# A change to a kernel

A Trainium2 kernel in raw Bass. Each change is traced through the code before it is run; then its result is given, and at the end why.

## The inputs

From the reference program:

~~~python
D_MODEL = 1024
BATCH = 1
SEQ = 256
DEPTH = 1
DEC_BATCH = 8
DEC_SEQ = 1
PAST_LEN = 2048
PAGE_SIZE = 128
DN_HEADS = 8
DN_DK = 128
DN_DV = 128
DN_KEY = DN_HEADS * DN_DK
DN_VAL = DN_HEADS * DN_DV
QKV_DIM = 2 * DN_KEY + DN_VAL
SHORT_CONV = 4
CHUNK = 64
CONF_DIM = D_MODEL
CONF_CONV = 31
N_EXPERTS = 32
TOP_K = 4
D_FF = D_MODEL
SWIGLU_LIMIT = 7.0
SWIGLU_ALPHA = 1.702
MOE_BLOCK = 64
NORM_EPS = 1e-6
IN_SPLITS = (QKV_DIM, QKV_DIM + DN_VAL, QKV_DIM + DN_VAL + DN_HEADS, QKV_DIM + DN_VAL + 2 * DN_HEADS,
             QKV_DIM + DN_VAL + 2 * DN_HEADS + 2 * CONF_DIM)
IN_DIM = QKV_DIM + DN_VAL + 2 * DN_HEADS + 2 * CONF_DIM + 2 * D_MODEL
kernel_name = 'hybrid_gdn_conformer_moe_decoder_step'
_drawn_inputs = setup_inputs
def setup_inputs(seed: int = 0) -> dict:
    key = jax.random.key(seed)
    ks = iter(jax.random.split(key, 40))
    def nrm(shape, s):
        return jax.random.normal(next(ks), shape, jnp.float32) * s
    def gain(shape):
        return 1.0 + nrm(shape, 0.05)
    D = D_MODEL
    return {
        'x_prompt': nrm((BATCH, SEQ, D), 1.0),
        'x_sample': nrm((DEC_BATCH, DEC_SEQ, D), 1.0),
        'c_prompt': nrm((BATCH, D), 1.0),
        'c_sample': nrm((DEC_BATCH, D), 1.0),
        'state_dn': nrm((DEPTH, DEC_BATCH, DN_HEADS, DN_DK, DN_DV), 0.1),
        'state_qkv_conv': nrm((DEPTH, DEC_BATCH, SHORT_CONV - 1, QKV_DIM), 1.0),
        'state_glu_conv': nrm((DEPTH, DEC_BATCH, CONF_CONV - 1, CONF_DIM), 0.5),
        'w_ada': nrm((DEPTH, D, 6 * D), 0.5 * D ** -0.5),
        'b_ada': nrm((DEPTH, 6 * D), 0.02),
        'g_pre_mix': gain((DEPTH, D)),
        'g_post_mix': gain((DEPTH, D)),
        'g_pre_ffn': gain((DEPTH, D)),
        'g_post_ffn': gain((DEPTH, D)),
        'w_in': nrm((DEPTH, D, IN_DIM), D ** -0.5),
        'w_qkv_conv': nrm((DEPTH, SHORT_CONV, QKV_DIM), SHORT_CONV ** -0.5),
        'a_log': jnp.log(jax.random.uniform(next(ks), (DEPTH, DN_HEADS), jnp.float32, 1.0, 16.0)),
        'dt_bias': nrm((DEPTH, DN_HEADS), 0.1),
        'g_dn_norm': gain((DEPTH, DN_DV)),
        'w_dw_conv': nrm((DEPTH, CONF_CONV, CONF_DIM), CONF_CONV ** -0.5),
        'b_dw_conv': nrm((DEPTH, CONF_DIM), 0.02),
        'g_ln_conv': gain((DEPTH, CONF_DIM)),
        'b_ln_conv': nrm((DEPTH, CONF_DIM), 0.02),
        'w_pw_conv': nrm((DEPTH, CONF_DIM, D), CONF_DIM ** -0.5),
        'b_pw_conv': nrm((DEPTH, D), 0.02),
        'w_out': nrm((DEPTH, D, D), D ** -0.5),
        'w_router': nrm((DEPTH, D, N_EXPERTS), D ** -0.5),
        'b_router': nrm((DEPTH, N_EXPERTS), 0.01),
        'w_gate_up': nrm((DEPTH, N_EXPERTS, D, 2 * D_FF), D ** -0.5),
        'b_gate_up': nrm((DEPTH, N_EXPERTS, 2 * D_FF), 0.02),
        'w_down': nrm((DEPTH, N_EXPERTS, D_FF, D), D_FF ** -0.5),
        'b_down': nrm((DEPTH, N_EXPERTS, D), 0.02),
    }
def setup_inputs(seed=0):
    import zlib
    import numpy as np
    out = dict(_drawn_inputs(seed))
    spreads = {}
    factors = {'g_post_ffn': 4.042,
     'b_ln_conv': 3.699,
     'b_pw_conv': 3.78,
     'b_router': 2.749,
     'b_gate_up': 8.0,
     'b_down': 8.0}
    for name, (base, spread) in spreads.items():
        noise = np.random.default_rng([zlib.crc32(name.encode()), seed]).standard_normal(out[name].shape)
        drawn = base * np.exp(spread * noise) if base else spread * noise
        out[name] = __import__('jax').numpy.asarray(drawn.astype(out[name].dtype))
    for name, factor in factors.items():
        out[name] = (out[name] * factor).astype(out[name].dtype)
    return out
~~~

## The kernel

This version passes the check below. Parts that the changes do not touch are left out, as marked.

~~~python
import concourse.bass as bass
from concourse import mybir
from contextlib import ExitStack
F32 = mybir.dt.float32
F32R = mybir.dt.float32r
BF16 = mybir.dt.bfloat16
I32 = mybir.dt.int32
ALU = mybir.AluOpType
ACT = mybir.ActivationFunctionType
AX = mybir.AxisListType
P = 128
D = 1024
KD = D // P
NPR = 256
NDE = 8
NT = NPR + NDE
H = 8
CH = 128
NC = NPR // CH
# ... lines 20 to 22 left out
E = 32
TOPK = 4
# ... lines 25 to 31 stand in the diff
NSTG = 6
LIMIT, ALPHA = 7.0, 1.702
# ... lines 34 to 36 left out
BW = 512
CPB = BW // P
RING = 4
# ... lines 40 to 71 left out
C_ADA1, C_QKV, C_Z, C_UV, C_UG, C_GCV, C_ADA2, C_GDN, C_PW, C_OUT = 0, 16, 40, 48, 56, 64, 72, 104, 112, 120
def build(nc, A, O):
    ctx = ExitStack()
    with ctx:
        def sb(name, shape, dt=F32):
            return ctx.enter_context(nc.sbuf_tensor(name, shape, dt))
        def sem(name):
            return ctx.enter_context(nc.semaphore(name))
# ... lines 80 to 85 left out
        hT = sb("hT", [P, KD, NT])
        qT = sb("qT", [P, KD, NT])
# ... lines 88 to 90 left out
        row = sb("row", [P, 2, NT])
        cg = sb("cg", [P, 4, KD, 1 + NDE])
        phase1 = ExitStack()
        def sb(name, shape, dt=F32):
            return phase1.enter_context(nc.sbuf_tensor(name, shape, dt))
# ... lines 96 to 99 left out
        gdnT = sb("gdnT", [P, KD, NT])
        cvT = sb("cvT", [P, KD, NT])
# ... lines 102 to 112 left out
        S = sb("S", [P, H, P])
# ... lines 114 to 124 left out
        stP = plain.enter_context(nc.sbuf_tensor("stP", [P, NSTG, UW], F32))
# ... lines 126 to 128 left out
        def sb(name, shape, dt=F32):
            return moe.enter_context(nc.sbuf_tensor(name, shape, dt))
# ... lines 131 to 133 left out
        G = sb("G", [P, UW])
        nl = hT[:, :, :].rearrange("p k n -> p (k n)")[:, 0:4 * KD * CAP].rearrange(
            "p (i k n) -> p i k n", i=4, n=CAP)
        Xg = sb("Xg", [CAP, D])
# ... lines 138 to 145 stand in the diff
        top8 = sb("top8", [P, 3, 8])
        s3 = sb("s3", [P, 4, 3])
# ... lines 148 to 150 left out
        rk = sb("rk", [P, 3, NTAB])
        tg = sb("tg", [P, 3, NTAB, 2])
        rowk = sb("rowk", [P, 3, TOPK])
        rowi = sb("rowi", [P, 3, TOPK], I32)
        tabi = sb("tabi", [CAP, NTAB], I32)
        tabg = sb("tabg", [P, NTAB])
# ... lines 157 to 160 left out
        GT = cg[0:E, :, :, :].rearrange("e a k n -> e (a k n)")[:, 0:NT]
        ss = sb("ss", [P, 3, 1])
        rs = sb("rs", [P, 3, 1])
        ps = ctx.enter_context(nc.psum_tensor("ps", [P, 8, 512], F32))
        def par(name):
            return pv[:, PV[name][0]:PV[name][1]]
        def con(name):
            return cv[:, CV[name][0]:CV[name][1]]
        ident, upper = con("ident"), con("upper")
        def cxc(name):
            return cx[:, CX[name][0]:CX[name][1]]
        wflat = work[:, :, :].rearrange("p a b -> p (a b)")
# ... lines 173 to 179 left out
        dmask = qT[0:H * NDE, :, :].rearrange("p k n -> p (k n)")[:, 0:4 * 512].rearrange("p (s n) -> p s n", s=4)
        Sd = wflat.rearrange("p (n v) -> p n v", v=P)
        gu_raw = ring[:, :, :, :].rearrange("p s k n -> p (s k n)").rearrange("p (u n) -> p u n", n=UW)
        dn_raw = work[:, :, :].rearrange("p (u a) n -> p u (a n)", a=2)
        raw = lambda i: gu_raw[:, i, :] if i < GU else dn_raw[:, i - GU, :]
        gu_low = ringL[:, :, :, :].rearrange("p s k n -> p (s k n)").rearrange("p (u n) -> p u n", n=UW)
        dn_low = workL[:, :, :].rearrange("p (u a) n -> p u (a n)", a=2)
# ... lines 187 to 194 stand in the diff
        fbt = [G[:, 0:D], G[:, D:2 * D], nl.rearrange("p i k n -> p (i k n)")[:, 0:D]]
        x1t = work[:, 3:6, :]
        g2t = gu_raw.rearrange("p u n -> p (u n)")[:, 12 * D:15 * D].rearrange("p (t n) -> p t n", n=D)
        sqt = stP[:, 2, 0:D]
        in_c, in_pv, in_cv, in_x, in_mix, in_x2, in_sd = (
            sem(n) for n in ("in_c", "in_pv", "in_cv", "in_x", "in_mix", "in_x2", "in_sd"))
        ring_in = [sem(f"ring_in{i}") for i in range(RING)]
        chunk_done = sem("chunk_done")
        chunk_taken = sem("chunk_taken")
# ... lines 204 to 220 left out
        u_done = sem("u_done"); vn_ready = sem("vn_ready"); o_done = sem("o_done"); o_ready = sem("o_ready")
        s_done = sem("s_done"); s_ready = sem("s_ready")
# ... lines 223 to 228 left out
        ln_sums = sem("ln_sums"); ln_centred = sem("ln_centred"); ln_power = sem("ln_power")
        ln_norm = sem("ln_norm"); conf_ready = sem("conf_ready")
        og_sq = sem("og_sq"); og_ss = sem("og_ss"); og_root = sem("og_root")
        mg_sig = sem("mg_sig"); merged_ready = sem("merged_ready")
        m_sq = sem("m_sq"); m_ss = sem("m_ss"); m_root = sem("m_root")
        x1_ready = sem("x1_ready")
        h2_ready = sem("h2_ready"); gt_spread = sem("gt_spread")
        in_moe = sem("in_moe")
        raw_in = ring_in + [sem(f"raw_in{i}") for i in range(RING, UNITS)]
        RING_END = 16 * NB // RING
        tm_done = sem("tm_done"); tm_copied = sem("tm_copied"); rows_out = [sem(f"rows_out{i}") for i in range(4)]; fb_out = sem("fb_out")
        rl_done = sem("rl_done"); rl_ready = sem("rl_ready"); rl_exp = sem("rl_exp"); sel_ready = sem("sel_ready")
        rank_done = sem("rank_done"); gate_ready = sem("gate_ready"); gt_done = sem("gt_done"); gt_copied = sem("gt_copied")
        hot_ready = sem("hot_ready"); tab_done = sem("tab_done"); tab_ready = sem("tab_ready"); tab_dup = sem("tab_dup")
        novf_ready = sem("novf_ready"); rows_ready = sem("rows_ready"); bias_done = sem("bias_done"); bias_copied = sem("bias_copied")
        block_chain = sem("block_chain"); zero_out = sem("zero_out")
        hi_done = sem("hi_done"); lo_done = sem("lo_done"); unit_used = sem("unit_used")
        ga_copied = sem("ga_copied"); gd_copied = sem("gd_copied"); fold_done = sem("fold_done")
# ... lines 247 to 253 stand in the diff
        def overflow(eng, body):
            eng.wait_ge(novf_ready, 1)
            n = eng.value_load(obi[0:1, OVF:OVF + 1], min_val=0, max_val=OVF)
            with eng.Fori(0, OVF) as b:
                with eng.If(b < n):
                    body(b + E, b)
            return n
        def link(eng, chain, ins):
            chain[1] += 1
            ins.then_inc(chain[0], 1)
# ... lines 264 to 272 stand in the diff
        block = ctx.enter_context(nc.Block())
        @block.sync
        def _(sp):
            sp.dma_start(cT[:, :, :], A["cT"]).then_inc(in_c, 16)
            sp.dma_start(pv[:, :], A["pv"]).then_inc(in_pv, 16)
# ... lines 278 to 283 stand in the diff
                if j == 0:
                    sp.dma_start(hT[:, :, :], A["xT"]).then_inc(in_x, 16)
                    sp.dma_start(wba[:, :, :], A["wba"]).then_inc(in_mix, 16)
                    sp.dma_start(xD[:, :, :, :], A["qkv_state"]).then_inc(in_mix, 16)
                    sp.dma_start(uD[:, :, :, :], A["glu_state"]).then_inc(in_mix, 16)
                if j == 8:
                    sp.wait_ge(memset_done, 1)
                    sp.dma_start(A["yrows"][E * CAP:, :].rearrange("(n p) d -> p n d", p=P),
# ... lines 292 to 298 stand in the diff
            sp.dma_start(O["q_sample"], xD[:, :, :, :]).then_inc(out_st, 16)
# ... lines 300 to 303 left out
            sp.dma_start(O["s_sample"], wflat).then_inc(out_st, 16)
            sp.wait_ge(outer_done, 16)
            sp.dma_start(qT[:, :, :], A["xT"]).then_inc(in_x2, 16)
            wgu = A["gate_up"].rearrange("e (k p) n -> e p k n", p=P)
            wdn = A["down"].rearrange("e (u a p) n -> e p u a n", p=P, a=2)
            def load(e, i):
                if i < GU:
                    src, dst = wgu[e, :, i, :], raw(i)
                else:
                    src, dst = wdn[e, :, i - GU, :, :], work[:, 2 * (i - GU):2 * (i - GU) + 2, :]
                sp.dma_start(dst, src).then_inc(raw_in[i], 16)
            for i in range(GU):
# ... lines 316 to 326 stand in the diff
                for i in range(UNITS):
                    sp.wait_ge(unit_used, UNITS * blk - UNITS + i + 1)
# ... lines 329 to 332 left out
            sp.wait_ge(all_done, 1)
            for t, (t0, m) in enumerate(TILES):
                for dst, src in ((facc, "fbrows"), (g2t, "g2rows"), (x1t, "x1rows")):
                    sp.dma_start(dst[0:m, t, :], A[src][t0:t0 + m, :]).then_inc(resid_in, 16)
            for t, (t0, m) in enumerate(TILES):
                sp.wait_ge(out_ready, t + 1)
                sp.dma_start(O["y"][t0:t0 + m, :], facc[0:m, t, :]).then_inc(out_st, 16)
            sp.wait_ge(out_st, 16 * (6 + len(TILES)))
        @block.tensor
        def _(pe):
            def chunk(n, cols=NT, rhs=None):
                j = n // CPB
                if n % CPB == 0:
                    pe.wait_ge(ring_in[j % RING], 16 * (j // RING + 1))
                pe.wait_ge(chunk_taken, n if n in (C_QKV, C_GDN) else n - 1)
                rhs = hT if rhs is None else rhs
                for k in range(KD):
                    mm = pe.matmul(ps[:, n % 2, 0:cols], ring[:, j % RING, k, (n % CPB) * P:(n % CPB + 1) * P],
                                   rhs[:, k, 0:cols], start=(k == 0), stop=(k == KD - 1))
                mm.then_inc(chunk_done, 1)
# ... lines 353 to 412 left out
            for c in range(NC):
# ... lines 414 to 486 left out
                mm.then_inc(o_done, 1)
# ... lines 488 to 491 left out
            pe.wait_ge(s_ready, NC)
# ... lines 493 to 498 left out
            pe.wait_ge(o_ready, NC)
# ... lines 500 to 505 stand in the diff
            mm.then_inc(ln_sums, 1)
            pe.wait_ge(in_sd, 16)
# ... lines 508 to 517 left out
            pe.wait_ge(vn_ready, NC)
# ... lines 519 to 534 left out
            for n in range(C_OUT, NB * CPB):
                chunk(n, NT, vT)
            for i in range(2):
                pe.wait_ge(m_sq, i + 2)
                if i == 0:
                    pe.wait_ge(drow_copy, 1)
                for k in range(KD):
# ... lines 542 to 548 stand in the diff
                                   start=(k == 0), stop=(k == KD - 1))
            mm.then_inc(rl_done, 1)
            def to_rows(n, src, t0, m):
                if n >= 2:
                    pe.wait_ge(tm_copied, n - 1)
                for k in range(KD):
                    tr = pe.transpose(ps[0:m, 4 + 2 * (n % 2) + k // 4, (k % 4) * P:(k % 4 + 1) * P], src[:, k, t0:t0 + m], ident)
# ... lines 556 to 559 left out
            pe.wait_ge(in_moe, 4 * 16)
# ... lines 561 to 570 left out
            for n in range(6, 9):
                to_rows(n, hT, *TILES[n - 6])
            pe.wait_ge(gate_ready, 1)
            pe.wait_ge(tm_copied, 9)
            for t, (t0, m) in enumerate(TILES):
                mm = pe.transpose(ps[0:E, 4, t0:t0 + m], r3[0:m, 5, t, :], ident[0:m, 0:m])
            mm.then_inc(gt_done, 1)
# ... lines 578 to 595 stand in the diff
                for k in range(KD):
                    tr = pe.matmul(ps[:, 0, CAP * k:CAP * (k + 1)], Xg[:, k * P:(k + 1) * P], ident[0:CAP, 0:CAP],
                                   start=True, stop=True)
                tr.then_inc(xt_done, 1)
            def body(blk, e):
# ... lines 601 to 605 left out
                for i in range(GU):
                    pe.wait_ge(lo_done, UNITS * blk + i + 1)
# ... lines 608 to 637 left out
            pe.wait_ge(bias_copied, 3)
# ... lines 639 to 643 left out
        def _(act):
            chain = [act_chain, 0]
            def take(n):
# ... lines 647 to 653 stand in the diff
                    act.wait_ge(chunk_done, CPB * (ADA_BLOCKS[a - 1] + 1))
# ... lines 655 to 672 stand in the diff
            act.activation(ba[0:NDE, 2, :], ps[0:NDE, 3, 4 * H:6 * H], ACT.Copy).then_inc(logit_copy, 1)
            act.wait_ge(in_mix, 3 * 16)
            def silu_qkv(m):
                act.wait_ge(conv_done, m + 1)
                act.activation((qT, kT, vT)[m // KD][:, m % KD, :], qc[:, m % 4, :], ACT.Silu).then_inc(qkv_ready, 1)
            for m in range(NQKV):
                n = C_QKV + m
                take(n)
# ... lines 681 to 683 left out
                act.activation(xD[:, m, :, SC - 1], ps[:, n % 2, NPR:NT], ACT.Copy).then_inc(chunk_taken, 1)
# ... lines 685 to 696 left out
            def l2_sqrt(i):
# ... lines 698 to 700 left out
                act.activation(rt[:, i % 4, :], ps[:, 4 + i % 2, 0:NT], ACT.Sqrt,
                               bias=con("eps")[:, 1:2]).then_inc(l2_root, 1)
# ... lines 703 to 724 left out
            def fill(k):
                for _ in range(min(k, len(filler))):
                    what, n = filler.pop(0)
                    if what == "chunk":
# ... lines 729 to 731 left out
                        dst = gcvT[:, n - C_GCV, :] if n < C_ADA2 else gdnT[:, n - C_GDN, :]
# ... lines 733 to 738 left out
            for c in range(NC):
# ... lines 740 to 755 left out
                for l in range(LEVELS):
# ... lines 757 to 760 left out
                    for g in range(2):
# ... lines 762 to 766 left out
                        act.activation(bZ[:, 4 * g:4 * g + 4, :], half(2 + g), ACT.Copy).then_inc(z_copied, 1)
                    fill(1)
                fill(1)
                if c > 0:
                    act.wait_ge(w_done, c)
                    act.activation(bX[:, :, :], two(2), ACT.Copy, scale=-1.0).then_inc(w_ready, 1)
                act.wait_ge(u_done, c + 1)
                act.activation(bM[:, :, :], two(6), ACT.Copy).then_inc(vn_ready, 1)
                fill(1)
                act.wait_ge(o_done, c + 1)
                act.activation(vT[:, :, tok], two(4), ACT.Copy).then_inc(o_ready, 1)
            fill(99)
            d2 = lambda i: dcol[:, i, :, :].rearrange("p h b -> p (h b)")
            act.wait_ge(dbc_done, 1)
# ... lines 781 to 792 stand in the diff
            act.wait_ge(ln_norm, 1)
            for k in range(KD):
                ins = act.activation(cvT[:, k, :], cvT[:, k, :], ACT.Silu, scale=par("g_ln")[:, k:k + 1],
                                     bias=par("b_ln")[:, k:k + 1])
            ins.then_inc(conf_ready, 1)
            act.wait_ge(drow_done, 1)
            act.activation(drow[:, :, :], ps[0:H * NDE, 2, 192:448].rearrange("p (a n) -> p a n", a=2), ACT.Copy
                           ).then_inc(drow_copy, 1)
            act.wait_ge(delta_ready, 2)
            act.activation(kT[:, :, :], vT[:, :, :], ACT.Square).then_inc(og_sq, 1)
            for h in range(H):
                act.wait_ge(og_ss, h + 1)
                act.activation(kT[:, h, :], ps[:, 6 + h % 2, 0:NT], ACT.Sqrt, bias=con("eps")[:, 2:3]).then_inc(og_root, 1)
            for n in range(C_PW, C_OUT):
                take(n)
                act.activation(hT[:, n - C_PW, :], ps[:, n % 2, 0:NT], ACT.Identity,
                               bias=par("b_pw")[:, n - C_PW:n - C_PW + 1]).then_inc(chunk_taken, 1)
# ... lines 810 to 823 left out
            for n in range(9):
                t0, m = TILES[n % 3]
                act.wait_ge(tm_done, n + 1)
                dst = rowbuf[n % 4][0:m, :]
                if n >= 4:
                    act.wait_ge(rows_out[n % 4], 16 * (n // 4))
                b0 = 4 + 2 * (n % 2)
                act.activation(dst, ps[0:m, b0:b0 + 2, :].rearrange("p b n -> p (b n)"), ACT.Copy).then_inc(tm_copied, 1)
                act.wait_ge(tm_copied, n + 1)
                act.dma_start((A["h2rows"], A["x1rows"], A["g2rows"])[n // 3][t0:t0 + m, :], dst).then_inc(rows_out[n % 4], 16)
            act.wait_ge(gt_done, 1)
# ... lines 835 to 841 stand in the diff
            act.activation(tabg[CAP:2 * CAP, :], tabg[0:CAP, :], ACT.Copy).then_inc(tab_dup, 1)
            def hi(blk, i):
                act.wait_ge(raw_in[i], 16 * blk + 16 + (RING_END if i < RING else 0))
                if not (isinstance(blk, int) and i < NSTG):
                    act.wait_ge(unit_used, UNITS * blk + i - NSTG + 1)
                act.activation(stH[:, i % NSTG, :], raw(i), ACT.Copy).then_inc(hi_done, 1)
            def rows_hi(blk):
                act.wait_ge(xt_done, blk + 1)
                act.activation(XS[:, :, 0:CAP], ps[:, 0, :].rearrange("p (k n) -> p k n", k=KD), ACT.Copy).then_inc(xsh_ready, 1)
            def rows_of(blk):
                act.wait_ge(unit_used, UNITS * blk + UNITS)
                act.activation(yl[:, :], ps[CAP:2 * CAP, 4:6, :].rearrange("p b n -> p (b n)"), ACT.Copy,
                               scale=gcol[CAP:2 * CAP, 0:1]).then_inc(yl_ready, 1)
            def body(blk, e):
# ... lines 856 to 859 left out
                act.wait_ge(unit_used, UNITS * blk + GU)
# ... lines 861 to 868 left out
                act.activation(AS[:, :, 0:CAP], nl[:, 2, :, :], ACT.Copy).then_inc(ash_ready, 1)
                rows_hi(blk + 1)
                hi(blk, GU + 3)
# ... lines 872 to 877 left out
                body(e, e)
# ... lines 879 to 885 stand in the diff
        @block.vector
        def _(dve):
# ... lines 888 to 904 stand in the diff
                    ins = dve.tensor_scalar(dst[:, k, 0:NPR], dst[:, k, 0:NPR], coef[:, k, 0:1], shift[:, k, 0:1],
                                            ALU.mult, ALU.add)
                return ins
            modulate(hT, cg[:, 0, :, :], adaT[:, 0, :, :]).then_inc(h_ready, 1)
# ... lines 909 to 912 left out
            for m in range(NQKV):
                n = C_QKV + m
                dve.wait_ge(chunk_taken, n + 1)
# ... lines 916 to 949 left out
            def conf_conv(n):
                for _ in range(min(n, len(taps))):
                    k, j = taps.pop(0)
                    out, src = cvT[:, k, 0:NPR], uP[:, k, j:j + NPR]
                    if j == 0:
                        dve.wait_ge(u_ready, k + 1)
                        ins = dve.tensor_scalar(out, src, wd[:, k, 0:1], par("b_dw")[:, k:k + 1], ALU.mult, ALU.add)
                    else:
                        dve.wait_ge(dve_chain, last[k])
                        ins = dve.scalar_tensor_tensor(out=out, in0=src, scalar=wd[:, k, j:j + 1], in1=out,
# ... lines 960 to 973 left out
            for i, src in ((0, 4), (1, 0)):
                ins = dve.tensor_tensor(bc8[:, i, :, :], ident[0:NDE, 0:NDE].unsqueeze(1).to_broadcast([NDE, H, NDE]),
# ... lines 976 to 981 left out
            for c in range(NC):
# ... lines 983 to 996 left out
                for h in range(H):
                    ins = dve.scalar_tensor_tensor(out=bA[:, h, :], in0=two(4)[:, h, :], scalar=tk[:, 0, c, h:h + 1],
# ... lines 999 to 1034 left out
                else:
                    dve.wait_ge(s_ready, c)
                    for h in range(H):
                        ins = dve.scalar_tensor_tensor(out=S[:, h, :], in0=S[:, h, :], scalar=gl[:, 0, h:h + 1],
                                                       in1=two(2)[:, h, :], op0=ALU.mult, op1=ALU.add)
                    ins.then_inc(s_ready, 1)
            conf_conv(len(taps))
            dve.wait_ge(chunk_done, C_GDN)
            for k in range(KD):
                dve.wait_ge(u_ready, k + 1)
                lk(dve.tensor_tensor(ctap[:, k % 2, :, :], uD[:, k, :, :], wd[:, k:k + 1, :].to_broadcast([P, NDE, CC]), ALU.mult))
                dve.tensor_reduce(dcv[:, k, :], ctap[:, k % 2, :, :], AX.X, ALU.add).then_inc(dcv_done, 1)
            dve.wait_ge(dcv_done, KD)
            dve.tensor_tensor(cvT[:, :, NPR:NT], dcv[:, :, :], par("b_dw").unsqueeze(2).to_broadcast([P, KD, NDE]),
# ... lines 1049 to 1055 stand in the diff
            dve.tensor_tensor(cvT[:, :, :], cvT[:, :, :], allrow, ALU.mult).then_inc(ln_norm, 1)
            dve.wait_ge(sk_done, 1)
# ... lines 1058 to 1100 left out
            for k in range(KD):
                ins = dve.scalar_tensor_tensor(out=qT[:, k, 0:NPR], in0=kT[:, k, 0:NPR], scalar=cg[:, 1, k, 0:1],
# ... lines 1103 to 1110 left out
            for k in range(KD):
                ins = dve.tensor_scalar(hT[:, k, 0:NPR], hT[:, k, 0:NPR], cg[:, 2, k, 0:1], adaT[:, 3, k, 0:1],
                                        ALU.mult, ALU.add)
            ins.then_inc(h2_ready, 1)
            R = lambda i: r3[:, i, :, :]
# ... lines 1116 to 1130 left out
            def running(dst, src):
                for t in range(3):
                    ins = dve.tensor_tensor_scan(r3[:, dst, t, :], ones[:, 0:E], r3[:, src, t, :], 0.0, ALU.mult, ALU.add)
# ... lines 1134 to 1144 left out
            dve.tensor_copy(hT[:, :, 0:NPR], cg[:, 3, :, 0:1].to_broadcast([P, KD, NPR])).then_inc(gt_spread, 1)
            lk(running(6, 3))
            dve.wait_ge(rl_exp, 1)
            lk(dve.tensor_tensor(R(4), R(4), R(3), ALU.mult))
            lk(dve.tensor_reduce(s3[:, 2, :], R(4), AX.X, ALU.add))
            lk(dve.tensor_scalar(s3[:, 2, :], s3[:, 2, :], 0.5, None, ALU.max))
            lk(dve.reciprocal(s3[:, 3, :], s3[:, 2, :]))
            dve.tensor_tensor(R(5), R(4), b3(s3[:, 3, :]), ALU.mult).then_inc(gate_ready, 1)
            dve.wait_ge(gate_ready, 1)
            dve.wait_ge(rank_done, 1)
# ... lines 1155 to 1160 stand in the diff
                lk(dve.scalar_tensor_tensor(out=eb[:, 0, :], in0=cnt, scalar=float(CAP * m), in1=eb[:, 0, :],
                                            op0=ALU.is_gt, op1=ALU.add))
            lk(dve.tensor_tensor_scan(eb[:, 1, :], ones[:, 0:E], eb[:, 0, :], 0.0, ALU.mult, ALU.add))
            lk(dve.tensor_tensor(eb[:, 2, :], eb[:, 1, :], eb[:, 0, :], ALU.subtract))
            blocks = cxc("blocks")
            bb = lambda a: a.unsqueeze(2).to_broadcast([P, OVF, E])
            be = lambda a: a.unsqueeze(1).to_broadcast([P, OVF, E])
# ... lines 1168 to 1170 left out
            lk(dve.tensor_tensor(prod, wsel, be(cxc("experts")), ALU.mult))
# ... lines 1172 to 1174 left out
            dve.tensor_copy(obi[:, 0:OVF], ob[:, 0, :])
# ... lines 1176 to 1201 stand in the diff
            b1 = lambda a: a.unsqueeze(1).to_broadcast([P, 3, E])
            lk(dve.tensor_scalar(R(8), R(7), float(CAP), None, ALU.is_ge))
            lk(dve.tensor_tensor(R(8), R(8), b1(eb[:, 3, :]), ALU.mult))
            lk(dve.tensor_tensor(R(8), R(8), b1(eb[:, 4, :]), ALU.add))
            lk(dve.tensor_tensor(R(8), R(8), R(7), ALU.add))
            lk(dve.tensor_tensor(R(8), R(8), R(3), ALU.mult))
            for k in range(TOPK):
# ... lines 1209 to 1229 left out
            def body(blk, e):
# ... lines 1231 to 1249 left out
                bias = lambda a: bcol[:, a * KD:(a + 1) * KD].unsqueeze(2).to_broadcast([P, KD, CAP])
# ... lines 1251 to 1269 left out
                lo(blk, GU + 3)
# ... lines 1271 to 1275 left out
                body(e, e)
# ... lines 1277 to 1294 stand in the diff
            pool.memset(ba[:, :, :], 0.0)
# ... lines 1296 to 1298 left out
            pool.wait_ge(in_x, 16)
            pool.tensor_tensor(qT[:, :, :], hT[:, :, :], hT[:, :, :], ALU.mult).then_inc(m_sq, 1)
            pool.wait_ge(in_cv, 16)
            chain = [pool_chain, 0]
# ... lines 1303 to 1389 left out
            pool.wait_ge(all_done, 1)
            pool.wait_ge(y_out, (n + E) * 16)
            pool.tensor_tensor(idxw[:, 1:2], idxc[0:1, :], idxc[0:1, :], ALU.add)
            for t, (t0, m) in enumerate(TILES):
                for k in range(TOPK):
# ... lines 1395 to 1400 stand in the diff
    i, j = np.arange(P)[:, None], np.arange(P)[None, :]
# ... lines 1402 to 1407 left out
    put("eps", np.array([[D * EPS, EPS, P * EPS, EPS]]) + 0 * i)
# ... lines 1409 to 1453 left out
def kernel(**inputs):
# ... lines 1455 to 1460 left out
    ins, outs = {}, {}
    for n, a in arrays.items():
        ins[n] = nc.dram_tensor(n + "_dram", a.shape, _mybir.dt.from_np(a.dtype), kind="ExternalInput").ap()
    for n, shape in SCRATCH.items():
        ins[n] = nc.dram_tensor(n + "_dram", shape, _mybir.dt.float32, kind="Internal").ap()
    for n, shape in OUTS.items():
        outs[n] = nc.dram_tensor(n + "_dram", shape, _mybir.dt.float32, kind="ExternalOutput").ap()
# ... lines 1468 to 1479 left out
~~~

## The check

Each version is built for the chip and then run in the instruction-level simulator with its race detector on. The run must end, and the outputs must be finite and agree with the reference within bounds. A version can fail by a data race, a semaphore race, a deadlock, NaN or inf, wrong values, a read of memory that it has not written, or a refusal by the build. The simulator fills memory that was never written with NaN and refuses most reads of bytes that still belong to an earlier tile.

## Change 1, to the kernel above

~~~diff
--- before.py
+++ after.py
@@ -25,7 +25,8 @@
 CAP = 64
 OVF = NT * TOPK // CAP
 NBLK = E + OVF
-NTAB = NBLK + 1
+GRP = 10
+NTAB = NBLK + 2
 UNITS = 12
 GU = 8
 UW = 2048
@@ -138,8 +139,8 @@
         qflat = qT[:, :, :].rearrange("p k n -> p (k n)")
         yl = qflat[0:CAP, 0:D]
         yb = qflat[0:CAP, D:2 * D]
+        wr = sb("wr", [P, KD, E])
         cx = sb("cx", [P, NCX])
-        wr = sb("wr", [P, KD, E])
         btab = sb("btab", [P, E * 2 * KD])
         bdn = sb("bdn", [E, D])
         r3 = sb("r3", [P, 12, 3, E])
@@ -187,8 +188,8 @@
         low = lambda i: gu_low[:, i, :] if i < GU else dn_low[:, i - GU, :]
         yg = gu_raw.rearrange("p u n -> p (u n)").rearrange("p (t k n) -> p t k n", k=TOPK, n=D)
         facc = work[:, 0:3, :]
-        selb = stP[:, 0:2, :].rearrange("p a n -> p (a n)")[:, 0:3 * 7 * CAP].rearrange(
-            "p (t e n) -> p t e n", t=3, e=7)
+        selb = [stP[:, i, 0:3 * GRP * CAP].rearrange("p (t e n) -> p t e n", t=3, e=GRP)
+                for i in range(2)]
         prod = stP[:, 3, :][:, 0:OVF * E].rearrange("p (b e) -> p b e", b=OVF)
         wsel = stP[:, 4, :][:, 0:OVF * E].rearrange("p (b e) -> p b e", b=OVF)
         rowbuf = [stP[:, a, i * D:(i + 1) * D] for a in (5, 2) for i in range(2)]
@@ -247,7 +248,7 @@
         t1_ready = sem("t1_ready"); sg_ready = sem("sg_ready"); act_ready = sem("act_ready"); ash_ready = sem("ash_ready")
         as_ready = sem("as_ready"); xt_done = sem("xt_done"); xsh_ready = sem("xsh_ready"); xs_ready = sem("xs_ready")
         idx_ready = sem("idx_ready"); xg_in = sem("xg_in"); yl_ready = sem("yl_ready"); y_ready = sem("y_ready"); y_out = sem("y_out")
-        all_done = sem("all_done"); tail_in = [sem(f"tail_in{t}") for t in range(3)]; f_ready = sem("f_ready")
+        all_done = sem("all_done"); tail_in = [sem(f"tail_in{t}") for t in range(3)]; f_ready = [sem("f_ready0")] * 2 + [sem("f_ready2")]
         resid_in = sem("resid_in")
         f_sq = sem("f_sq"); out_ready = sem("out_ready")
         TILES = ((0, P), (P, P), (NPR, NDE))
@@ -264,9 +265,17 @@
             eng.wait_ge(chain[0], chain[1])
         ADA_BLOCKS = [j for j, (name, c0) in enumerate(BLOCKS) if name == "ada"]
         FILL = ([("chunk", n) for n in range(C_GCV, C_ADA2)] + [("ada", a) for a in range(4, 13)]
-                + [("chunk", n) for n in range(C_GDN, C_PW)])
+                + [("chunk", n) for n in range(C_GDN, C_GDN + CPB)])
         wd = par("w_dw").rearrange("p (k j) -> p k j", j=CC)
         CONV_DVE, CONV_POOL = ((0, 1, 2), (3, 4, 5)), slice(6, 8)
+        def add_experts(eng, chain, t):
+            m = TILES[t][1]
+            f = facc[0:m, t, :]
+            eng.wait_ge(tail_in[t], 16 * TOPK)
+            eng.wait_ge(resid_in, 9 * 16)
+            for k in range(TOPK - 1):
+                link(eng, chain, eng.tensor_tensor(f, f, yg[0:m, t, k, :], ALU.add))
+            eng.tensor_tensor(f, f, yg[0:m, t, TOPK - 1, :], ALU.add).then_inc(f_ready[t], 1)
         bank = lambda b: ps[:, b, :]
         half = lambda b: ps[:, b, :].rearrange("p (h n) -> p h n", h=4)
         two = lambda b: ps[:, b:b + 2, :].rearrange("p b (h n) -> p (b h) n", h=4)
@@ -278,6 +287,9 @@
             sp.dma_start(cv[:, :], A["cv"]).then_inc(in_cv, 16)
             w = {n: A[n].rearrange("(k p) n -> p k n", p=P) for n in ("ada", "in", "pw", "out")}
             for j, (name, c0) in enumerate(BLOCKS):
+                if j == C_PW // CPB - 1 + RING:
+                    sp.wait_ge(s_ready, NC)
+                    sp.dma_start(wflat, A["sdn"]).then_inc(in_sd, 16)
                 if j >= RING:
                     sp.wait_ge(chunk_done, CPB * (j - RING + 1))
                 sp.dma_start(ring[:, j % RING, :, :], w[name][:, :, c0:c0 + BW]).then_inc(ring_in[j % RING], 16)
@@ -292,7 +304,6 @@
                                  S[:, :, :].rearrange("p h n -> p (h n)").unsqueeze(1).to_broadcast([P, OVF * CAP // P, D])
                                  ).then_inc(zero_out, 16)
             sp.wait_ge(s_ready, NC)
-            sp.dma_start(wflat, A["sdn"]).then_inc(in_sd, 16)
             sp.dma_start(O["s_prompt"], S[:, :, :]).then_inc(out_st, 16)
             sp.wait_ge(conv_done, NQKV)
             sp.dma_start(O["q_prompt"], q3[:, :, :]).then_inc(out_st, 16)
@@ -316,11 +327,12 @@
                 sp.wait_ge(chunk_done, CPB * (NB - RING + i // 2 + 1))
                 load(0, i)
             sp.wait_ge(out_st, 6 * 16)
-            sp.dma_start(cx[:, :], A["cx"]).then_inc(in_moe, 16)
+            sp.dma_start(wr[:, :, :], A["wr"]).then_inc(in_moe, 16)
             for i in range(GU, UNITS):
                 load(0, i)
+            sp.wait_ge(in_moe, 16)
             sp.wait_ge(h2_ready, 1)
-            sp.dma_start(wr[:, :, :], A["wr"]).then_inc(in_moe, 16)
+            sp.dma_start(cx[:, :], A["cx"]).then_inc(in_moe, 16)
             sp.dma_start(btab[:, :], A["btab"]).then_inc(in_moe, 16)
             sp.dma_start(bdn[:, :], A["bdn"]).then_inc(in_moe, 16)
             def body(blk, e):
@@ -500,6 +512,8 @@
             for k in range(KD):
                 mm = pe.matmul(ps[:, 4, 0:NT], ones[:, :], cvT[:, k, :], start=(k == 0), stop=(k == KD - 1))
             mm.then_inc(ln_sums, 1)
+            for n in range(C_GDN + CPB, C_PW):
+                chunk(n)
             pe.wait_ge(ln_power, 1)
             for k in range(KD):
                 mm = pe.matmul(ps[:, 5, 0:NT], ones[:, :], qT[:, k, :], start=(k == 0), stop=(k == KD - 1))
@@ -542,7 +556,7 @@
                     mm = pe.matmul(ps[:, 2, 0:NT], ones[:, :], gcvT[:, k, :], start=(k == 0), stop=(k == KD - 1))
                 mm.then_inc(m_ss, 1)
             pe.wait_ge(h2_ready, 1)
-            pe.wait_ge(in_moe, 4 * 16)
+            pe.wait_ge(in_moe, 16)
             for t, (t0, m) in enumerate(TILES):
                 for k in range(KD):
                     mm = pe.matmul(ps[0:m, 3, E * t:E * (t + 1)], hT[:, k, t0:t0 + m], wr[:, k, :],
@@ -578,18 +592,19 @@
             pe.wait_ge(gt_copied, 1)
             pe.wait_ge(in_moe, 4 * 16)
             for t, (t0, m) in enumerate(TILES):
-                if t > 0:
-                    pe.wait_ge(bias_copied, t)
+                if t > 1:
+                    pe.wait_ge(bias_copied, t - 1)
                 for n in range(2):
-                    mm = pe.matmul(ps[0:m, 4 + n, :], GT[:, t0:t0 + m], bdn[:, n * 512:(n + 1) * 512], start=True, stop=True)
+                    mm = pe.matmul(ps[0:m, 4 + 2 * (t % 2) + n, :], GT[:, t0:t0 + m], bdn[:, n * 512:(n + 1) * 512], start=True, stop=True)
                 mm.then_inc(bias_done, 1)
-            for g in range(NTAB // 7):
-                for t, (t0, m) in enumerate(TILES):
-                    pe.wait_ge(hot_ready, 3 * g + t + 1)
-                for e in range(7):
+            for g in range(NTAB // GRP):
+                pe.wait_ge(hot_ready, g + 1)
+                for e in range(0, GRP, 2):
+                    b = GRP * g + e
                     for t, (t0, m) in enumerate(TILES):
-                        mm = pe.matmul(ps[0:CAP, 3, 2 * (7 * g + e):2 * (7 * g + e) + 2], selb[0:m, t, e, :],
-                                       tg[0:m, t, 7 * g + e, :], start=(t == 0), stop=(t == 2))
+                        mm = pe.matmul(ps[:, 3, 2 * b:2 * b + 4],
+                                       selb[g % 2][0:m, t, e:e + 2, :].rearrange("p e n -> p (e n)"),
+                                       tg[0:m, t, b:b + 2, :].rearrange("p e a -> p (e a)"), start=(t == 0), stop=(t == 2))
                 mm.then_inc(tab_done, 1)
             def rows_in(blk):
                 pe.wait_ge(xg_in, 16 * blk + 16)
@@ -647,7 +662,6 @@
                 act.wait_ge(chunk_done, n + 1)
             act.wait_ge(in_c, 16)
             act.activation(cT[:, :, :], cT[:, :, :], ACT.Silu).then_inc(c_silu, 1)
-            act.wait_ge(in_pv, 16)
             def rows(a):
                 act.wait_ge(ada_rows, a + 1)
                 if a >= 1:
@@ -655,18 +669,20 @@
                 act.activation(arow[:, :], ps[0:1 + NDE, a % 2, :], ACT.Copy).then_inc(ada_copied, 1)
             def columns(a):
                 take(CPB * ADA_BLOCKS[a] + CPB - 1)
+                if a == 0:
+                    act.wait_ge(in_pv, 16)
                 for i in range(CPB):
                     n = CPB * a + i
                     act.activation(adaT[:, n // KD, n % KD, :], ps[:, a % 2, (1 + NDE) * i:(1 + NDE) * (i + 1)],
                                    ACT.Identity, bias=par("b_ada")[:, n:n + 1]).then_inc(chunk_taken, 1)
+            act.wait_ge(m_ss, 1)
+            act.wait_ge(in_cv, 16)
+            act.activation(row[:, 0, :], ps[:, 2, 0:NT], ACT.Sqrt, bias=con("eps")[:, 0:1]).then_inc(m_root, 1)
             for a in range(4):
                 if a > 0:
                     columns(a - 1)
                 rows(a)
             columns(3)
-            act.wait_ge(m_ss, 1)
-            act.wait_ge(in_cv, 16)
-            act.activation(row[:, 0, :], ps[:, 2, 0:NT], ACT.Sqrt, bias=con("eps")[:, 0:1]).then_inc(m_root, 1)
             act.wait_ge(logit_done, 1)
             act.wait_ge(memset_done, 1)
             act.activation(ba[:, 0:2, :], ps[:, 3, 0:4 * H].rearrange("p (t n) -> p t n", t=2), ACT.Copy)
@@ -781,12 +797,16 @@
             act.activation(d2(1), ps[:, 2, 0:64], ACT.Exp)
             act.activation(dcol[:, 2:4, :, :].rearrange("p a h b -> p (a h b)"), ps[:, 2, 64:192], ACT.Copy
                            ).then_inc(dbc_copy, 1)
+            for n in range(C_GDN + CPB, C_PW):
+                take(n)
+                act.activation(gdnT[:, n - C_GDN, :], ps[:, n % 2, 0:NT], ACT.Copy).then_inc(chunk_taken, 1)
+                if n == C_GDN + CPB:
+                    act.wait_ge(ln_centred, 1)
+                    act.wait_ge(o_done, NC)
+                    act.activation(qT[:, :, :], cvT[:, :, :], ACT.Square).then_inc(ln_power, 1)
             act.wait_ge(chunk_taken, C_PW)
             act.activation(gdnT[:, :, :], gdnT[:, :, :], ACT.Sigmoid).then_inc(mg_sig, 1)
             act.activation(gcvT[:, :, :], gcvT[:, :, :], ACT.Sigmoid).then_inc(mg_sig, 1)
-            act.wait_ge(ln_centred, 1)
-            act.wait_ge(o_done, NC)
-            act.activation(qT[:, :, :], cvT[:, :, :], ACT.Square).then_inc(ln_power, 1)
             act.wait_ge(ln_sums, 2)
             act.activation(row[:, 0, :], ps[:, 5, 0:NT], ACT.Sqrt, scale=1.0 / D, bias=con("eps")[:, 3:4]
                            ).then_inc(ln_power, 1)
@@ -835,7 +855,8 @@
             act.activation(GT[:, :], ps[0:E, 4, 0:NT], ACT.Copy).then_inc(gt_copied, 1)
             for t, (t0, m) in enumerate(TILES):
                 act.wait_ge(bias_done, t + 1)
-                act.activation(fbt[t][0:m, :], ps[0:m, 4:6, :].rearrange("p b n -> p (b n)"), ACT.Copy).then_inc(bias_copied, 1)
+                b0 = 4 + 2 * (t % 2)
+                act.activation(fbt[t][0:m, :], ps[0:m, b0:b0 + 2, :].rearrange("p b n -> p (b n)"), ACT.Copy).then_inc(bias_copied, 1)
                 act.wait_ge(bias_copied, t + 1)
                 act.dma_start(A["fbrows"][t0:t0 + m, :], fbt[t][0:m, :]).then_inc(fb_out, 16)
             act.wait_ge(tab_ready, 1)
@@ -879,7 +900,7 @@
             n = overflow(act, body)
             rows_of(n + (E - 1))
             for t, (t0, m) in enumerate(TILES):
-                act.wait_ge(f_ready, t + 1)
+                act.wait_ge(f_ready[t], 1 + t % 2)
                 act.activation(sqt[0:m, :], facc[0:m, t, :], ACT.Square, accum_out=ss[0:m, t, :]).then_inc(f_sq, 1)
                 act.wait_ge(f_sq, 2 * t + 1)
                 act.activation(rs[0:m, t, :], ss[0:m, t, :], ACT.Sqrt, bias=con("eps")[0:m, 0:1]).then_inc(f_sq, 1)
@@ -888,17 +909,18 @@
             chain = [dve_chain, 0]
             lk = lambda ins: link(dve, chain, ins)
             dve.wait_ge(in_pv, 16)
+            allrow = row[:, 1:2, :].to_broadcast([P, KD, NT])
+            dve.wait_ge(m_root, 1)
+            lk(dve.reciprocal(row[:, 1, :], row[:, 0, :]))
+            dve.wait_ge(in_x, 16)
+            dve.wait_ge(m_sq, 1)
+            lk(dve.tensor_tensor(hT[:, :, :], hT[:, :, :], allrow, ALU.mult))
             dve.wait_ge(chunk_taken, C_QKV)
             lk(dve.scalar_tensor_tensor(out=cg[:, 0, :, :], in0=adaT[:, 1, :, :], scalar=1.0,
                                         in1=par("g_pre_mix").unsqueeze(2).to_broadcast([P, KD, 1 + NDE]),
                                         op0=ALU.add, op1=ALU.mult))
             lk(dve.tensor_scalar(cg[:, 0, :, :], cg[:, 0, :, :], float(D) ** 0.5, None, ALU.mult))
-            dve.wait_ge(m_root, 1)
-            lk(dve.reciprocal(row[:, 1, :], row[:, 0, :]))
-            dve.wait_ge(in_x, 16)
-            dve.wait_ge(m_sq, 1)
             def modulate(dst, coef, shift):
-                lk(dve.tensor_tensor(dst[:, :, :], dst[:, :, :], row[:, 1:2, :].to_broadcast([P, KD, NT]), ALU.mult))
                 lk(dve.tensor_tensor(dst[:, :, NPR:NT], dst[:, :, NPR:NT], coef[:, :, 1:], ALU.mult))
                 lk(dve.tensor_tensor(dst[:, :, NPR:NT], dst[:, :, NPR:NT], shift[:, :, 1:], ALU.add))
                 for k in range(KD):
@@ -1049,7 +1071,6 @@
                               ALU.add).then_inc(conf_done, 1)
             dve.wait_ge(ln_sums, 1)
             lk(dve.tensor_scalar(row[:, 1, :], ps[:, 4, 0:NT], 1.0 / D, None, ALU.mult))
-            allrow = row[:, 1:2, :].to_broadcast([P, KD, NT])
             dve.tensor_tensor(cvT[:, :, :], cvT[:, :, :], allrow, ALU.subtract).then_inc(ln_centred, 1)
             dve.wait_ge(ln_power, 2)
             lk(dve.reciprocal(row[:, 1, :], row[:, 0, :]))
@@ -1155,6 +1176,19 @@
             lk(dve.tensor_scalar(R(7), ps[:, 2, 0:3 * E].rearrange("p (t e) -> p t e", t=3), 1.0, None, ALU.add))
             lk(dve.tensor_tensor(R(7), R(7), R(3), ALU.mult))
             lk(dve.tensor_scalar(R(7), R(7), -1.0, None, ALU.add))
+            lk(dve.tensor_copy(rk[:, :, 0:E], R(7)))
+            lk(dve.tensor_copy(tg[:, :, 0:E, 1], R(5)))
+            lk(dve.tensor_copy(tg[:, :, :, 0], cxc("tokid").unsqueeze(2).to_broadcast([P, 3, NTAB])))
+            def hot(g):
+                if g > 1:
+                    dve.wait_ge(tab_done, g - 1)
+                for t in range(3):
+                    ins = dve.tensor_tensor(selb[g % 2][:, t, :, :], cxc("iota").unsqueeze(1).to_broadcast([P, GRP, CAP]),
+                                            rk[:, t, GRP * g:GRP * g + GRP].unsqueeze(2).to_broadcast([P, GRP, CAP]),
+                                            ALU.is_equal)
+                ins.then_inc(hot_ready, 1)
+            for g in range(E // GRP):
+                hot(g)
             cnt = ps[:, 2, 3 * E:4 * E]
             lk(dve.tensor_scalar(eb[:, 0, :], cnt, float(CAP), None, ALU.is_gt))
             for m in range(2, -(-NT // CAP)):
@@ -1176,26 +1210,21 @@
             dve.tensor_copy(obi[:, OVF:OVF + 1], eb[:, 1, E - 1:E]).then_inc(novf_ready, 1)
             lk(dve.tensor_tensor(ob[:, 2, :], blocks, ob[:, 1, :], ALU.subtract))
             lk(dve.tensor_scalar(ob[:, 2, :], ob[:, 2, :], float(CAP), float(CAP), ALU.mult, ALU.add))
-            lk(dve.tensor_copy(rk[:, :, 0:E], R(7)))
-            lk(dve.tensor_copy(tg[:, :, 0:E, 1], R(5)))
-            lk(dve.tensor_copy(tg[:, :, :, 0], cxc("tokid").unsqueeze(2).to_broadcast([P, 3, NTAB])))
             for t in range(3):
                 lk(dve.tensor_tensor(prod, wsel, be(r3[:, 7, t, :]), ALU.mult))
                 lk(dve.tensor_reduce(rk[:, t, E:NBLK], prod, AX.X, ALU.add))
                 lk(dve.tensor_tensor(rk[:, t, E:NBLK], rk[:, t, E:NBLK], ob[:, 2, :], ALU.subtract))
                 lk(dve.tensor_tensor(prod, wsel, be(r3[:, 5, t, :]), ALU.mult))
                 lk(dve.tensor_reduce(tg[:, t, E:NBLK, 1], prod, AX.X, ALU.add))
-            for g in range(NTAB // 7):
-                for t in range(3):
-                    if g > 0:
-                        dve.wait_ge(tab_done, g)
-                    dve.tensor_tensor(selb[:, t, :, :], cxc("iota").unsqueeze(1).to_broadcast([P, 7, CAP]),
-                                      rk[:, t, 7 * g:7 * g + 7].unsqueeze(2).to_broadcast([P, 7, CAP]),
-                                      ALU.is_equal).then_inc(hot_ready, 1)
-            dve.wait_ge(tab_done, NTAB // 7)
-            tab = ps[0:CAP, 3, 0:2 * NTAB].rearrange("p (e a) -> p e a", a=2)
-            dve.tensor_copy(tabi[:, :], tab[:, :, 0])
-            dve.tensor_copy(tabg[0:CAP, :], tab[:, :, 1]).then_inc(tab_ready, 1)
+            for g in range(E // GRP, NTAB // GRP):
+                hot(g)
+            dve.wait_ge(tab_done, NTAB // GRP)
+            for i in range(2):
+                tab = ps[CAP * i:CAP * (i + 1), 3, 0:2 * NTAB].rearrange("p (e b a) -> p e b a", b=2, a=2)
+                pair = lambda a: a.rearrange("p (e b) -> p e b", b=2)[:, :, i]
+                dve.tensor_copy(pair(tabi[:, :]), tab[:, :, i, 0])
+                ins = dve.tensor_copy(pair(tabg[0:CAP, :]), tab[:, :, i, 1])
+            ins.then_inc(tab_ready, 1)
             lk(dve.tensor_scalar(eb[:, 3, :], eb[:, 2, :], float(CAP), float(CAP * (E - 1)), ALU.mult, ALU.add))
             lk(dve.tensor_scalar(eb[:, 4, :], cxc("experts"), float(CAP), None, ALU.mult))
             lk(dve.tensor_tensor(eb[:, 3, :], eb[:, 3, :], eb[:, 4, :], ALU.subtract))
@@ -1277,18 +1306,17 @@
             n = overflow(dve, lambda blk, b: body(blk, dve.value_load(obi[0:1, bass.ds(b, 1)], min_val=0, max_val=E - 1)))
             rows_of(n + (E - 1))
             dve.memset(s3[0:1, 0, 0:1], 0.0).then_inc(all_done, 1)
-            for t, (t0, m) in enumerate(TILES):
-                dve.wait_ge(tail_in[t], 16 * TOPK)
-                dve.wait_ge(resid_in, 9 * 16)
+            def finish(t):
+                m = TILES[t][1]
                 f = facc[0:m, t, :]
-                lk(dve.tensor_tensor(f, f, yg[0:m, t, 0, :], ALU.add))
-                for k in range(1, TOPK - 1):
-                    lk(dve.tensor_tensor(f, f, yg[0:m, t, k, :], ALU.add))
-                dve.tensor_tensor(f, f, yg[0:m, t, TOPK - 1, :], ALU.add).then_inc(f_ready, 1)
                 dve.wait_ge(f_sq, 2 * t + 2)
                 lk(dve.reciprocal(rs[0:m, t, :], rs[0:m, t, :]))
                 lk(dve.scalar_tensor_tensor(out=f, in0=f, scalar=rs[0:m, t, :], in1=g2t[0:m, t, :], op0=ALU.mult, op1=ALU.mult))
                 dve.tensor_tensor(f, f, x1t[0:m, t, :], ALU.add).then_inc(out_ready, 1)
+            for t in range(2):
+                add_experts(dve, chain, t)
+            for t in range(3):
+                finish(t)
         @block.gpsimd
         def _(pool):
             pool.memset(ones[:, :], 1.0)
@@ -1395,6 +1423,7 @@
                     pool.indirect_dma_start(out=yg[0:m, t, k, :], out_offset=None, in_=A["yrows"],
                                             in_offset=bass.IndirectOffsetOnAxis(ap=rowi[0:m, t, k:k + 1], axis=0)
                                             ).then_inc(tail_in[t], 16)
+            add_experts(pool, chain, 2)
 def consts():
     import numpy as np
     c = np.zeros((P, NCV), np.float32)
~~~

### Trace

1. Hunks in diff order.
- `GRP = 10`, and `NTAB` grows from 49 to 50.
- `wr` is allocated before `cx`.
- `selb` becomes two slots, stP[0] and stP[1].
- `f_ready` becomes a list of semaphores.
- FILL loses chunks 108..111, and `add_experts` is defined.
- The `sdn` load moves into the ring loop, and the wr/cx load order is swapped.
- PE gains four GDN chunks after `ln_sums`; its first router wait becomes 16.
- Bias matmuls alternate bank pairs 4-5 and 6-7; table matmuls are paired in bank 3.
- ACT: the `m_root` Sqrt and the `in_pv` wait move, it gains a take loop for 108..111, and bias copies follow the banks.
- DVE: the rms scaling of hT goes early, `hot(g)` is split, the table read is in two halves, and the tail is split.
- Pool adds the experts for t=2.

2. Sizes. OVF = 264*4//64 = 16, NBLK = 48, NTAB = 50, so there are five groups of ten. One selb slot holds 3*10*64 = 1920 of 2048 floats. Slots 0 and 1 are disjoint from `prod` (3), `wsel` (4) and `rowbuf` (5, 2). rk, tg, tabi and tabg grow by 12+24+4+4 = 44 bytes, which is small.

3. Paired matmul. Stationary `selb[g % 2][0:m, t, e:e + 2, :]` is [m,128], moving tg is [m,4], and the output is ps[0:128,3,2b:2b+4]. Partitions 0..63 hold one-hot e, and its own values are columns 0,1. Partitions 64..127 hold e+1, with its values in columns 2,3. The read splits 100 columns as (25,2,2) and takes `tab[:, :, i, 0]` from partitions 64*i. For i=1, b=9 this gives column 18 through `pair`, partition 64 up. Correct. The last pair is 48,49, columns 96..99. Each group of t=0..2 closes before the next start. The PSUM page says first_mm clears bits, not data, so finished columns survive.

4. Can selb be overwritten early? hot(0) and hot(1) are free; hot(2) waits tab_done >= 1, so group 0 is done with slot 0. hot(4) waits 3, so group 2 is done. PE waits `hot_ready, g + 1`, and one increment rides on the third write of each group in the FIFO Vector queue. Groups 0..2 need columns 0..29, all written before the loop by linked copies. Group 3 (30..39) is issued after the overflow columns are filled. The order holds.

5. Columns 48 and 49 of rk and of tg's gate half: who writes them? Columns E:NBLK stop at 47. Column 48 had to be initialised already, in lines left out. Whether that write spans to NTAB is not printed. A memset of the whole or of NBLK onwards covers 49; this stays an open risk.

6. Does PE reach bank 2 while DVE still reads `cnt`? Groups 3 and 4 need hot(3), issued after those reads, and PE enters the blocks only after group 4. The wait cycle also closes: hot(2) needs tab_done 1, which needs gates, gt and bias, none of which follow hot(2) on DVE.

7. Bias banks. t=0 uses 4-5, t=1 uses 6-7, t=2 uses 4-5 after `bias_copied` >= 1. Before t=0, PE has waited tm_copied 9 and gt_copied 1, so to_rows 7 (6-7), to_rows 8 (4-5) and the GT transpose are drained. ACT reads `b0 = 4 + 2 * (t % 2)`, which matches.

8. in_moe. wr is the first increment; sp waits 16 before issuing cx, so PE's 16 can be met only by wr. The printed `pe.wait_ge(in_moe, 4 * 16)` after the first to_rows block remains, before omitted lines 561 to 570. Those presumably hold the rank matmuls behind `rank_done`, which DVE awaits before tokid and iota. A cx read in the omitted DVE lines before rank_done cannot be checked. wr now sits at cx's old start and is written before h2_ready. wr is 1024 bytes; NCX and the older tensor there are not printed. Another open risk.

9. sdn load. C_PW//CPB - 1 + RING = 28-1+4 = 31, and NB is 128/4 = 32, so the trigger occurs at the last block. Block 27, with chunks 108..111, was issued at j=27. At j=31 sp waits s_ready 2, which needs only filler chunks up to 107. It then issues sdn before waiting chunk_done 112. PE produces 112 before `pe.wait_ge(in_sd, 16)`. No cycle. The previous order also implied chunk_done 112; whether o matmuls read work is unprinted, but o_done is emitted before the PE's final s_ready wait.

10. Chunks 108..111. PE: 108 waits taken 107, 109 waits 108, 110 waits 109, 111 waits 110. ACT copies 108, waits ln_centred, squares and increments ln_power, then takes 109. ln_centred needs ln_sums 1, given before chunk 108, so PE is never needed further. `dbc_done` must precede ln_sums' successor waits: the old ACT also waited it before ln_power while PE waited ln_power, so it lies earlier on PE. Sigmoid waits taken 112. hT is still the modulated input, because PW drains come later.

11. The moved Sqrt. ACT now waits `m_ss` 1 before rows(0). If PE made m_ss after the ada blocks, ACT and PE would wait on each other. PE lines 353 to 412 are left out and untouched. Its inputs are in_x (loaded at j=0), pool's square and ones, all free of ACT's ada work, so an early matmul is possible. This cannot be settled from the print. On DVE the in-place scaling waits m_root, in_x and m_sq 1, so pool's read of hT is over; each step is linked. `allrow` is defined before its uses. In the layer norm its row bytes are overwritten after the linked scaling.

12. `in_pv` on ACT: columns(0) is the first par reader and waits for it. Closed there.

13. Tail. ACT waits f_ready0 at 1, f_ready0 at 2, and f_ready2 at 1 (1+2%2). DVE alone increments the first, Pool the other. No waits mix. DVE adds t=0,1, then finishes 0,1,2; finish(2) waits f_sq 6, which follows ACT's read of Pool's result. Pool waits tail_in[2] 64 and resid_in 144, so yg and facc have landed. Operands are SBUF only, legal for GpSimd. Pool's link count is sound only if the dynamic body never used `pool_chain`; `block_chain` exists for blocks, but those lines are omitted.

14. Weighing. No printed line yields a failure. The ranked residual risks are m_ss's place on PE (deadlock), early wr bytes and early cx readers (race), and column 49's initialisation (unwritten read). The riskiest new access is the double-buffered selb write, closed by `dve.wait_ge(tab_done, g - 1)`. The forecast is a pass, with moderate confidence.

Verdict before the run: it passes the check (chance of passing: 68 in 100).

### Result

The version failed with a semaphore race.

~~~text
SemaphoreRace: PE (I-2101) waits for semaphore $110 ring_in3 >= 128, which can be met by SP (I-122) (incremented it to 128) and also by SP (I-142) (incremented it to 144): on hardware the wait may pass after either.
~~~

## Trying a fix

PE's wait for `ring_in3` at 128 belongs to block 31, before chunk 124. I-122's count of 128 fits that block's load; I-142's 144 fits `load(0, 3)`, since `raw_in[3]` is `ring_in[3]`. That load waits only for `chunk_done` 4 * (28 + 1 + 1) = 120, so it precedes PE's wait. Formerly `sdn` followed block 31's load; its completion likely carried the order through PE's `in_sd` wait and `outer_done`. The line `if j == C_PW // CPB - 1 + RING:` puts `sdn` before block 31, while blocks 28 to 30 stay ahead. The repair must order `load(0, 3)` after the counted increment. An SP wait there keeps `sdn` early; going by their `chunk_done` gates alone, `load(0, 1)` and `load(0, 2)` also run ahead of their PE waits, so all four get it.

~~~diff
--- before.py
+++ after.py
@@ -326,4 +326,6 @@
             for i in range(GU):
                 sp.wait_ge(chunk_done, CPB * (NB - RING + i // 2 + 1))
+                if i < RING:
+                    sp.wait_ge(ring_in[i], RING_END)
                 load(0, i)
             sp.wait_ge(out_st, 6 * 16)
~~~

`RING_END` is 16 * 32 // 4 = 128, the full count of each ring semaphore, and SP alone issues the next increment, after its wait. PE's wait may still pass late, but the extra increment now follows the counted ones. No cycle arises: all ring loads are already issued. The remaining risk is a fault hidden so far, chiefly a left-out DVE read of `cx` that relied on PE's former `in_moe` wait, or column 49. A pass is likelier than not. Chance of passing: 77 in 100.

The patched version passed the check.

The patched version passed, though not on a chip. The patch cures the fault and keeps `sdn` early; unit 0's wait is redundant, since 116 finished chunks already cover block 28. By the same reading, blocks 29 and 30 still stand ahead of `sdn`, so only unit 3's wait restores an order that the change took away. The cause's "so it precedes PE's wait" and "also run ahead" should say "can", the second by the `chunk_done` gates alone. "must order `load(0, 3)` after the counted increment" is too narrow: ordering it after PE's wait would do. The part of `outer_done` in that order rests on left-out lines. The order does not need it: PE's `in_sd` wait stands before the chunks that bring `chunk_done` to 120, for which `load(0, 3)` waits.

## Why change 1 failed

For a wait for at least a count, an uncounted increment is safe after the wait or after the counted increments. This is the check's semaphore rule. Before the change, `sdn`'s place behind block 31 supplied the second order.

The Trainium skill's DMA page says two in-flight DMAs sharing a semaphore can fill each other's count: a chip could read stale weights (not run). It also denies FIFO completion per issuing engine, so the place of `load(0, 3)` behind block 31 on SP's queue does not keep its increments out of PE's count.

The trace in hindsight. Step 9 stopped short. It quoted the new place of the `sdn` load at block 31, then tested only for a deadlock cycle and for readers of `work`. It never asked what PE's `pe.wait_ge(in_sd, 16)` had implied about block 31.

No step visited `raw_in = ring_in + [...]` or the `load(0, i)` loop. Setting block 31's count beside the gate of unit 3 would have shown two increments able to meet one wait.

Step 14's "No printed line yields a failure" is therefore false. The risks it ranked, the place of `m_ss`, the early `wr` bytes and `cx` readers, and column 49, are not in the message. The patched version leaves all of them unchanged, so in the simulator none of them failed it.

To carry over. When a DMA is moved ahead of another on its queue, list the waits that its completion used to cover, and for every semaphore shared by two phases check that the later increment is ordered after the last wait of the earlier phase, or after the increments which that wait counts.
